# A change to a kernel

A Trainium2 kernel in raw Bass. Each change is traced through the code before it is run; then its result is given, and at the end why.

## The inputs

From the reference program:

~~~python
D_MODEL = 1024
BATCH = 1
SEQ = 1024
DEPTH = 1
DEC_BATCH = 1
DEC_SEQ = 64
PAST_LEN = 1024
CHUNK = 64
WINDOW = 128
WINDOW_CHUNKS = WINDOW // CHUNK
HEAD_DIM = 64
ATTN_HEADS = 8
KV_HEADS = 2
ATTN_GROUP = ATTN_HEADS // KV_HEADS
RET_HEADS = 8
RET_HEAD_DIM = 64
ATTN_WIDTH = ATTN_HEADS * HEAD_DIM
KV_WIDTH = KV_HEADS * HEAD_DIM
RET_WIDTH = RET_HEADS * RET_HEAD_DIM
MIX_WIDTH = ATTN_WIDTH + RET_WIDTH
IN_WIDTH = ATTN_WIDTH + 2 * KV_WIDTH + 4 * RET_WIDTH
PEER_HEADS = 8
PEER_KEYS = 128
PEER_EXPERTS = PEER_KEYS * PEER_KEYS
PEER_QDIM = 256
PEER_HALF = PEER_QDIM // 2
PEER_TOPK = 16
PEER_BLOCK = 128
EPS = 1e-6
NEG_INF = -1e30
kernel_name = "hymba_swa_retention_peer_stream_step"
_drawn_inputs = setup_inputs
def setup_inputs(seed: int = 0) -> dict:
    key = jax.random.key(seed)
    ks = jax.random.split(key, 18)
    f32 = jnp.float32
    nrm = lambda k, shape, scale: jax.random.normal(k, shape, f32) * scale
    return {
        "x_prompt": nrm(ks[0], (BATCH, SEQ, D_MODEL), 1.0),
        "x_sample": nrm(ks[1], (DEC_BATCH, DEC_SEQ, D_MODEL), 1.0),
        "cache_attn_k": nrm(ks[2], (DEPTH, DEC_BATCH, WINDOW, KV_HEADS, HEAD_DIM), 1.0),
        "cache_attn_v": nrm(ks[3], (DEPTH, DEC_BATCH, WINDOW, KV_HEADS, HEAD_DIM), 1.0),
        "state_ret": nrm(ks[4], (DEPTH, DEC_BATCH, RET_HEADS, RET_HEAD_DIM, RET_HEAD_DIM), 1.0),
        "attn_norm_g": 1.0 + nrm(ks[5], (DEPTH, D_MODEL), 0.01),
        "w_in": nrm(ks[6], (DEPTH, D_MODEL, IN_WIDTH), D_MODEL ** -0.5),
        "attn_sinks": nrm(ks[7], (DEPTH, ATTN_HEADS), 0.5),
        "ret_norm_g": 1.0 + nrm(ks[8], (DEPTH, RET_WIDTH), 0.01),
        "w_out": nrm(ks[9], (DEPTH, MIX_WIDTH, D_MODEL), MIX_WIDTH ** -0.5),
        "ffn_norm_g": 1.0 + nrm(ks[10], (DEPTH, D_MODEL), 0.01),
        "peer_w_q": nrm(ks[11], (DEPTH, D_MODEL, PEER_HEADS * PEER_QDIM), D_MODEL ** -0.5),
        "peer_sub_keys": nrm(ks[12], (DEPTH, PEER_HEADS, 2, PEER_KEYS, PEER_HALF), PEER_HALF ** -0.5),
        "peer_u": nrm(ks[13], (DEPTH, PEER_EXPERTS, D_MODEL), D_MODEL ** -0.5),
        "peer_v": nrm(ks[14], (DEPTH, PEER_EXPERTS, D_MODEL), 0.5),
        "final_norm_g": 1.0 + nrm(ks[15], (D_MODEL,), 0.01),
    }
def setup_inputs(seed=0):
    import zlib
    import numpy as np
    out = dict(_drawn_inputs(seed))
    spreads = {}
    factors = {'attn_sinks': 77.236, 'ret_norm_g': 55.908, 'final_norm_g': 187.697, 'ffn_norm_g': 20.294}
    for name, (base, spread) in spreads.items():
        noise = np.random.default_rng([zlib.crc32(name.encode()), seed]).standard_normal(out[name].shape)
        drawn = base * np.exp(spread * noise) if base else spread * noise
        out[name] = __import__('jax').numpy.asarray(drawn.astype(out[name].dtype))
    for name, factor in factors.items():
        out[name] = (out[name] * factor).astype(out[name].dtype)
    return out
~~~

## The kernel

This version passes the check below. Parts that the changes do not touch are left out, as marked.

~~~python
from contextlib import ExitStack
import numpy as np
import concourse.bass as bass
from concourse import mybir
ALU = mybir.AluOpType
ACT = mybir.ActivationFunctionType
F32 = mybir.dt.float32
I32 = mybir.dt.int32
U32 = mybir.dt.uint32
AX_X = mybir.AxisListType.X
P = 128
D = 1024
KC = D // P
CHUNK = 64
WINDOW = 128
HD = 64
HEADS = 8
KVH = 2
RH = 8
AW = HEADS * HD
KVW = KVH * HD
RW = RH * HD
IN_W = AW + 2 * KVW + 4 * RW
C_KA, C_VA = AW, AW + KVW
C_QR = AW + 2 * KVW
C_KR, C_VR, C_GT = C_QR + RW, C_QR + 2 * RW, C_QR + 3 * RW
PH = 8
NKEY = 128
TOPK = 16
HC = 2 * PH
EPS = 1e-6
SLOTS = PH * TOPK
PROMPT_BLOCKS = 8
NBLK = PROMPT_BLOCKS + 1
SAMPLE = PROMPT_BLOCKS
MASKED_DIST = 1e30 * 256
WCOLS = 256
N_IN, N_OUT, N_Q = IN_W // WCOLS, D // WCOLS, 2 * PH * 128 // WCOLS
PIECES = N_IN + N_OUT + N_Q
WRING = 3
EARLY = 8
# ... lines 42 to 50 stand in the diff
def u_slots(b):
# ... lines 52 to 68 stand in the diff
    return 2 if b == 0 else next(blocks.index(b) for blocks, _ in PHASES if b in blocks)
def sharing(b):
    return [c for c in range(b + 1) if place(c) == place(b)]
QUAD = 4
PIECE = 16
LEAD = 8
# ... lines 75 to 83 stand in the diff
    vs = [("v", v, k) for k in range(first, min(end, rows(v)))] if v is not None else []
    lead = LEAD if us else 0
    items = [("load", u, 0)] * bool(us) + us[:lead // 2]
    if vs and not first:
        items.append(("spread", v, 0))
    items += us[lead // 2:lead]
    if prev[1] is not None:
        items.append(("final", prev[1], 0))
    if not vs:
        return items + us[lead:] + [("weights", u, 0)]
    at, n = lead, len(vs) // QUAD
    for q in range(n):
# ... lines 96 to 101 stand in the diff
        items += us[at:to]
        if us and at < len(us) == to:
# ... lines 104 to 109 stand in the diff
        items = []
        for seg in segs:
            items += seg_items(prev, seg)
# ... lines 113 to 121 stand in the diff
        for kind, b, k in items:
            if kind == "u":
# ... lines 124 to 129 stand in the diff
    SPARE = 6
    def __init__(self, blocks, items):
        g = len(blocks)
        begun = blocks == PHASES[1][0]
        self.slots = len(items)
        at, self.base = 0.0, {}
# ... lines 136 to 144 left out
        for n, (kind, u, _) in enumerate(items):
# ... lines 146 to 151 left out
    def slot(self, step, n, part=0.0):
        at = self.base[step] + self.width[step] * (n - self.done.get(step, 0) + part)
        n = int(at / self.total * (self.slots - self.SPARE)) if self.slots else 0
        return max([n] + [end for start, end in self.floors if at >= start])
def shape_constants():
# ... lines 157 to 160 left out
    dist = np.where(valid, np.abs(q[:, None] - k[None, :]), MASKED_DIST).astype(np.float32)
    lg = np.log(1.0 - 2.0 ** (-5.0 - np.arange(RH))).astype(np.float32).astype(np.float64)
    scale = HD ** -0.5
    j, i = np.arange(P)[:, None], np.arange(P)[None, :]
    seen = (j // CHUNK) <= (i // CHUNK)
# ... lines 166 to 169 left out
    for h in range(RH):
        g = np.exp(lg[h])
        decay[:, h % 2, h // 2] = np.where(seen, g ** np.abs(i - j), 0.0) * scale
        half = slice(HD * (h % 2), HD * (h % 2) + HD)
        gin[half, h // 2] = g ** (np.arange(P) + 1.0)
        gout[:, 0, h] = g ** (P - 1.0 - np.arange(P)) * scale
# ... lines 176 to 186 stand in the diff
                       new_k_sample, new_v_sample, new_s_sample):
    u_table, v_table = peer_u[0], peer_v[0]
    w_views = [w[0].rearrange("(k p) n -> p k n", p=P) for w in (w_in, w_out, peer_w_q)]
# ... lines 190 to 202 left out
    with ExitStack() as ctx:
        def sb(name, shape, dt=F32):
            return ctx.enter_context(nc.sbuf_tensor(name, shape, dt))
        def sem(name):
            return ctx.enter_context(nc.semaphore(name))
# ... lines 208 to 231 stand in the diff
        proj_of, pq_of = {0: early[:, 0:IN_W]}, {0: early[:, 0:HC * P]}
        for blocks, _ in PHASES[1:]:
            for g, b in enumerate(blocks):
# ... lines 235 to 241 stand in the diff
            assert off[0] <= WORK
            return work[:, off[0] - n:off[0]]
        KW = WINDOW + P
# ... lines 245 to 256 left out
        squares = part(RW)
# ... lines 258 to 265 left out
        best_v = part(PH * TOPK).rearrange("p (h k) -> p h k", k=TOPK)
        top_i = part(HC * TOPK).bitcast(U32).rearrange("p (c k) -> p c k", k=TOPK)
        best_p = part(PH * TOPK).bitcast(U32).rearrange("p (h k) -> p h k", k=TOPK)
        pos_u = part(2 * SLOTS).bitcast(U32).rearrange("p (s n) -> p s n", s=2)
        off[0] = 0
# ... lines 271 to 284 stand in the diff
        g_stat = sb("g_stat", [P, 2, PH])
        u_idx = sb("u_idx", [P, UBUF, SLOTS], I32)
        v_idx = sb("v_idx", [P, VBUF, P], I32)
# ... lines 288 to 299 stand in the diff
        keys_in = sem("keys_in")
        x_landed = [sem(f"x_landed{g}") for g in range(3)]
        w_landed = [sem(f"w_landed{i}") for i in range(WRING)]
        x1_stored = [sem(f"x1_stored{g}") for g in range(3)]
        sample_packed = sem("sample_packed")
        x1_in = sem("x1_in")
        landed = [sem(f"landed{i}") for i in range(RING)]
        y_stored = sem("y_stored")
        side_stored = sem("side_stored")
        vec_step = sem("vec_step")
        act_step = sem("act_step")
        cleared = sem("cleared")
        keys_tr = sem("keys_tr")
# ... lines 313 to 335 left out
        first_experts = sem("first_experts")
        expert_ready = sem("expert_ready")
        expert_tr, expertT_ready = sem("expert_tr"), sem("expertT_ready")
# ... lines 339 to 344 stand in the diff
        block = ctx.enter_context(nc.Block())
        class Threader:
            def __init__(self, item):
                self.item = item
            def phase(self, n):
                blocks, _ = PHASES[n]
                self.pace, self.todo, self.at = Pace(blocks, PLAN[n]), PLAN[n], 0
            def upto(self, n):
                while self.at < min(n, len(self.todo)):
                    self.item(*self.todo[self.at])
                    self.at += 1
            def step(self, name, n, part=0.0):
                self.upto(self.pace.slot(name, n, part))
            def rest(self):
                self.upto(len(self.todo))
        class Chain:
            def __init__(self, eng, own):
                self.eng, self.own, self.count, self.last = eng, own, {}, None
            def put(self, ins, signal=None):
                signal = signal or self.own
                ins.then_inc(signal, 1)
                self.count[signal.name] = self.count.get(signal.name, 0) + 1
                self.last = (signal, self.count[signal.name])
            def settle(self):
                self.eng.wait_ge(*self.last)
# ... lines 370 to 382 stand in the diff
                b0, G = blocks[0], len(blocks)
                m = n - WRING
                if m < 0 and b0:
                    sp.wait_ge(q_done, N_Q * b0)
                elif 0 <= m < N_IN:
                    sp.wait_ge(in_done, N_IN * b0 + (m + 1) * G)
                elif N_IN <= m < N_IN + N_OUT:
                    sp.wait_ge(out_done, N_OUT * b0 + (m - N_IN + 1) * G)
                elif m >= 0:
                    sp.wait_ge(q_done, N_Q * b0 + (m - N_IN - N_OUT + 1) * G)
                sp.dma_start(wbuf[:, n % WRING], w_piece(n)).then_inc(w_landed[n % WRING], 16)
            def stream(blocks, ns):
                b0, G = blocks[0], len(blocks)
                for n in ns:
# ... lines 397 to 407 left out
                    if m == N_IN + N_OUT:
                        for g, b in enumerate(blocks):
                            th.step("norm2", g)
                            T = rows(b)
                            sp.wait_ge(x1_ready, N_OUT * b0 + (N_OUT - 1) * G + g + 1)
# ... lines 413 to 418 stand in the diff
                    sp.wait_ge(h2_ready, users[-2] + 1)
                    sp.wait_ge(x1_stored[g], 16 * (len(users) - 1))
                sp.dma_start(x_of[b][0:rows(b), :], x_rows(b)).then_inc(x_landed[g], 16)
            def store_window_and_state(b):
                T = rows(b)
                sp.wait_ge(proj_ready, N_IN * NBLK)
                for c, old, dst_p, dst_s in ((C_KA, cache_k, new_k_prompt, new_k_sample),
                                             (C_VA, cache_v, new_v_prompt, new_v_sample)):
                    dst = (dst_s if b == SAMPLE else dst_p)[0, 0].rearrange("t h d -> t (h d)")
                    sp.dma_start(dst[WINDOW - T:WINDOW, :], proj_of[b][0:T, c:c + KVW]).then_inc(side_stored, 16)
                    if b == SAMPLE:
                        sp.wait_ge(cache_in, 64)
                        sp.dma_start(dst[0:WINDOW - T, :], old[T:WINDOW, :]).then_inc(side_stored, 16)
                sp.wait_ge(state_ready, b + 1)
                dst = (new_s_sample if b == SAMPLE else new_s_prompt)[0, 0].rearrange("(a e) d f -> e d a f", e=2)
                for e in range(2):
# ... lines 435 to 441 stand in the diff
                G = len(blocks)
                if not G:
                    th.rest()
                    continue
                b0 = blocks[0]
                if b0 == 0:
                    load_x(0)
                    sp.dma_start(const[:], tables).then_inc(consts_in, 16)
                    for t, src in ((g_attn, attn_norm_g[0]), (g_ffn, ffn_norm_g[0]), (g_ret, ret_norm_g[0]),
                                   (sinks, attn_sinks[0]), (g_fin, final_norm_g)):
                        sp.dma_start(t[:], src.partition_broadcast(P)).then_inc(consts_in, 16)
                    sp.dma_start(sims[:, :, :], peer_sub_keys[0].rearrange("h c n d -> n (h c) d")
                                 ).then_inc(keys_in, 16)
                    sp.dma_start(cache_k[:], cache_attn_k[0, 0].rearrange("t h d -> t (h d)")).then_inc(cache_in, 16)
                    sp.dma_start(cache_v[:], cache_attn_v[0, 0].rearrange("t h d -> t (h d)")).then_inc(cache_in, 16)
                    old = state_ret[0, 0].rearrange("(a e) d f -> e d a f", e=2)
                    for e in range(2):
                        half = slice(HD * e, HD * e + HD)
                        sp.dma_start(state_s[half, :, :], old[e]).then_inc(cache_in, 16)
# ... lines 461 to 473 left out
                if blocks[-1] == SAMPLE:
                    th.step("peer", G - 1, 0.98)
                    sp.wait_ge(expert_ready, 2 * NBLK)
                    low, high = slice(0, 64), slice(64, 128)
                    for buf, i, cols in ((u_idx, SAMPLE % UBUF, high), (u_gate, SAMPLE % UBUF, high),
                                         (u_x, SAMPLE % UXBUF, slice(0, D))):
                        width = cols.stop - cols.start
                        sp.dma_start(buf[high, i, 0:width], buf[low, i, cols]).then_inc(sample_packed, 16)
                th.rest()
            sp.wait_ge(y_stored, 16 * NBLK)
            sp.wait_ge(side_stored, 16 * 10)
            for b in (0, PROMPT_BLOCKS - 1, SAMPLE):
                sp.wait_ge(x1_stored[place(b)], 16 * len(sharing(b)))
        @block.gpsimd
        def _(pool):
            pool.memset(spread[:], 0.0).then_inc(cleared, 1)
# ... lines 490 to 501 stand in the diff
                if kind == "u":
                    i, n = b % UBUF, u_before(b) + k
                    if b == 0 and k == 0:
                        pool.wait_ge(first_experts, 1)
                        pool.wait_ge(x1_stored[place(0)], 16)
                    if k == (SLOTS // 2 if b == 0 else 0):
                        pool.wait_ge(expert_ready, 2 * b + 1)
                        if b == SAMPLE:
                            pool.wait_ge(sample_packed, 48)
                    gather(order["u", n], u_table, u_idx[:, i, k:k + 1])
                elif kind == "v":
                    i, n, t = b % VBUF, v_before(b) + k, v_token(b, k)
                    if k == 0:
                        pool.wait_ge(expertT_ready, b + 1)
                    gather(order["v", n], v_table, v_idx[:, i, t:t + 1])
            th = Threader(item)
            for n_phase, (blocks, _) in enumerate(PHASES):
                th.phase(n_phase)
                th.rest()
        @block.scalar
        def _(act):
# ... lines 523 to 543 stand in the diff
                        act.wait_ge(sample_packed, 48)
                    if b:
                        ch.settle()
# ... lines 547 to 552 stand in the diff
                act.wait_ge(weightT_ready, v + 1)
                if n >= 2:
                    act.wait_ge(summed, (n - 1) * PIECE // QUAD)
                else:
                    act.wait_ge(cleared, 3)
# ... lines 558 to 576 stand in the diff
                if ch.last:
                    ch.settle()
                ch.put(nc.scalar.activation(junk[0:T, :], x_of[b][0:T, :], ACT.Square,
                                            accum_out=norm_s[0:T, g:g + 1]), sq)
# ... lines 581 to 584 left out
            def squares_1(blocks):
                for g, b in enumerate(blocks):
                    th.step("norm1", g)
                    act.wait_ge(x_landed[place(b)], 16 * len(sharing(b)))
# ... lines 589 to 597 left out
            def projected(blocks, pieces):
                G = len(blocks)
                for p in pieces:
                    for g, b in enumerate(blocks):
# ... lines 602 to 605 left out
                        dst, src = proj_of[b][0:T, p * WCOLS:(p + 1) * WCOLS], ps[0:T, 2 + m % 2, 0:WCOLS]
                        if p < KVH:
                            dst = proj_of[b][0:T, 0:AW].rearrange("p (j v d) -> p j v d", v=KVH, d=HD)[:, :, p, :]
                            src = src.rearrange("p (j d) -> p j d", d=HD)
                        ch.put(copy(dst, src), proj_ready)
            th = Threader(item)
            for n_phase, (blocks, _) in enumerate(PHASES):
# ... lines 613 to 631 left out
                for g, b in enumerate(blocks):
# ... lines 633 to 657 left out
                    for i in range(4):
                        act.wait_ge(probs_tr, 4 * b + i + 1)
                        src = ps[:, i, :].rearrange("p (h s q) -> p h s q", h=2, s=2)
# ... lines 661 to 693 left out
                if blocks[-1] == SAMPLE:
                    act.wait_ge(side_stored, 16 * 10)
# ... lines 696 to 724 left out
        def _(dve):
            ch = Chain(dve, vec_step)
            v_ = nc.vector
            def item(kind, b, k):
                if kind == "u":
# ... lines 730 to 735 stand in the diff
                n = u_before(u) + k
                if k == 0:
                    dve.wait_ge(ux_ready, u + 1)
                    if u:
                        dve.wait_ge(weight_ready, u)
                row = await_tile(dve, "u", n)
                ch.put(v_.tensor_tensor_reduce(out=row, in0=row, in1=ux_ps, scale=1.0, scalar=0.0,
                                               op0=ALU.mult, op1=ALU.add, accum_out=hidden[:, k:k + 1]), dots_done)
            def weights(u):
# ... lines 745 to 752 left out
                else:
                    ch.put(v_.memset(weight[:], 0.0))
                    ch.settle()
                    for half in (slice(0, 64), slice(64, 128)):
# ... lines 757 to 775 stand in the diff
                                               in1=g_fin[0:T, :], op0=ALU.mult, op1=ALU.mult), y_ready)
            def norm(b, g, sq, ms, sd, gain, out, out_sem):
                T = rows(b)
# ... lines 779 to 784 left out
                def last():
                    ch.put(v_.scalar_tensor_tensor(out=out[0:T, :], in0=x_of[b][0:T, :],
                                                   scalar=norm_s[0:T, 6 + g:7 + g], in1=gain[0:T, :],
                                                   op0=ALU.mult, op1=ALU.mult), out_sem)
# ... lines 789 to 817 left out
            for n_phase, (blocks, _) in enumerate(PHASES):
# ... lines 819 to 826 left out
                for g, b in enumerate(blocks):
# ... lines 828 to 852 left out
                    for e in range(2):
                        dve.wait_ge(ret_done, 2 * b + e + 1)
                        src = ps[0:T, e, :].rearrange("p (a i) -> p a i", i=P)[:, :, 0:T]
# ... lines 856 to 938 left out
                for g, b in enumerate(blocks):
# ... lines 940 to 952 left out
                    for h0, h1 in ((0, PH // 2), (PH // 2, PH)) if b == 0 else ((0, PH),):
# ... lines 954 to 958 left out
                        shape = [T, H, TOPK, TOPK]
# ... lines 960 to 1006 left out
                    if b >= VBUF:
                        dve.wait_ge(summed, quads_before(b - VBUF) + v_quads(b - VBUF))
                    ch.put(v_.tensor_copy(v_idx[:, b % VBUF, 0:T], ps[:, 0, 0:T]), expertT_ready)
                th.rest()
        @block.tensor
        def _(pe):
# ... lines 1013 to 1024 stand in the diff
                tiles = [await_tile(pe, "v", v_before(v) + QUAD * q + i) for i in range(QUAD)]
                for c in range(2):
                    for i, (t, tile) in enumerate(zip(tokens, tiles)):
                        j = 32 * (t // 32)
                        at = 32 * ((QUAD * q + i) % (2 * PIECE)) + 31 - t % 32
                        mm = pe.matmul(ps[j:j + 32, B_ACC + c, :], spread[:, at:at + 32],
                                       tile[:, 512 * c:512 * c + 512], start=(t % 32 == 0),
                                       stop=(t % 32 == 31), skip_group_check=True)
                mm.then_inc(summed, 1)
            def transposed(bank, T, src, count, signal, width=P):
                for c in range(count):
                    mm = pe.transpose(ps[0:width, bank, c * P:c * P + T], src(c), ident[0:T, 0:T])
                mm.then_inc(signal, 1)
# ... lines 1038 to 1056 left out
            def product(grp, name, first, p, m, b, signal):
                n, T = first + p, rows(b)
                pe.wait_ge(w_landed[n % WRING], 16 * (grp * len(range(n % WRING, PIECES, WRING)) + n // WRING + 1))
                for k in range(KC):
                    if k == KC // 2:
                        th.step(name, m, 0.5)
                    mm = pe.matmul(ps[0:T, 2 + m % 2, 0:WCOLS], act_of[b][:, k, 0:T], wbuf[:, n % WRING, k, :],
                                   start=(k == 0), stop=(k == KC - 1))
                mm.then_inc(signal, 1)
# ... lines 1066 to 1068 left out
            for n_phase, (blocks, _) in enumerate(PHASES):
# ... lines 1070 to 1090 left out
                for g, b in enumerate(blocks):
# ... lines 1092 to 1106 left out
                    for h in range(HEADS):
                        half = slice(HD * (h // 4), HD * (h // 4) + HD)
                        c = (h % 2) * KW
                        mm = pe.matmul(ps[0:T, h // 2, c + lo:c + hi], qT[half, h % 4, 0:T], kT_win[half, lo:hi],
# ... lines 1111 to 1114 left out
                    for e in range(2):
                        pe.wait_ge(scores_read, 4 * b + e + 1)
                        half = slice(HD * e, HD * e + HD)
                        for a in range(RH // 2):
                            mm = pe.matmul(ps[0:T, e, a * P:a * P + T], krT[half, a, 0:T], qrT[half, a, 0:T],
# ... lines 1120 to 1232 left out
def kernel(**inputs):
# ... lines 1234 to 1238 left out
    for name, a in feeds:
        arrays[f"in_{name}_dram"] = a
        args.append(nc.dram_tensor(f"in_{name}_dram", a.shape, mybir.dt.from_np(a.dtype), kind="ExternalInput").ap())
    for i, shape in enumerate(_OUTS):
        args.append(nc.dram_tensor(f"out_{i}_dram", shape, F32, kind="ExternalOutput").ap())
# ... lines 1244 to 1246 left out
~~~

## The check

Each version is built for the chip and then run in the instruction-level simulator with its race detector on. The run must end, and the outputs must be finite and agree with the reference within bounds. A version can fail by a data race, a semaphore race, a deadlock, NaN or inf, wrong values, a read of memory that it has not written, or a refusal by the build. The simulator fills memory that was never written with NaN and refuses most reads of bytes that still belong to an earlier tile.

## Change 1, to the kernel above

~~~diff
--- before.py
+++ after.py
@@ -42,9 +42,10 @@
 EARLY_LOADS = EARLY + 2
 UXBUF = 2
 UBUF = 4
-VBUF = 5
+VBUF = 6
+WTBUF = 6
 WORK = 6144
-RING = 14
+RING = 13
 SLOPES = [2.0 ** (-8.0 * (h + 1) / HEADS) for h in range(HEADS)]
 def rows(b):
     return CHUNK if b == SAMPLE else P
@@ -52,17 +53,19 @@
     return SLOTS // 2 if b == SAMPLE else SLOTS
 def u_before(b):
     return SLOTS * b
+DENSE = [3, 4, 5]
+V_AT = {b: i for i, b in enumerate(b for b in range(NBLK) if b not in DENSE)}
 def v_before(b):
-    return P * b
+    return P * V_AT[b]
 def v_token(b, i):
     groups = rows(b) // 32
     return 32 * (i % groups) + i // groups
 PHASES = [
     ([0], []),
     ([1, 2], [(0, None), (None, 0, 0, 64)]),
-    ([3, 4], [(1, 0, 64, 128), (2, 1)]),
-    ([5, 6], [(3, 2), (4, 3)]),
-    ([7, 8], [(5, 4), (6, 5)]),
+    ([3, 4], [(1, 0, 64, 128), (2, 1, 0, 64)]),
+    ([5, 6], [(3, 1, 64, 128), (4, 2, 0, 64)]),
+    ([7, 8], [(5, 2, 64, 128), (6, None)]),
     ([], [(7, 6), (8, 7), (None, 8)]),
 ]
 def place(b):
@@ -75,9 +78,9 @@
 def v_quads(b):
     return rows(b) // QUAD
 def quads_before(b):
-    return P * b // QUAD
+    return v_before(b) // QUAD
 def pieces_before(b):
-    return P * b // PIECE
+    return v_before(b) // PIECE
 def seg_items(prev, seg):
     (u, v), (first, end) = seg[:2], seg[2:] or (0, P)
     us = [("u", u, k) for k in range(u_slots(u))] if u is not None else []
@@ -96,6 +99,8 @@
         items += vs[QUAD * q:QUAD * q + QUAD]
         through = first // QUAD + q
         piece = through // (PIECE // QUAD) + 1
+        if through == v_quads(v) * 3 // 4:
+            items.append(("x1", v, 0))
         if through % (PIECE // QUAD) == 1 and piece * PIECE < rows(v):
             items.append(("spread", v, piece))
         to = min(len(us), lead + -(-len(us) * (q + 1) // n))
@@ -104,6 +109,38 @@
             items.append(("weights", u, 0))
         at = max(at, to)
     return items
+GROUP = 4
+GROUPS = P * len(DENSE) // GROUP
+I2 = NKEY // 2
+PAIRS = I2 // 2
+SESSIONS = [(0, 0), (0, 1), (1, 1), (1, 0)]
+DENSE_SLOTS = PAIRS * len(SESSIONS)
+def dense_items():
+    items = [(0, ("digits", 0, 0))]
+    for n, (half, _) in enumerate(SESSIONS):
+        if n % 2 == 0:
+            items += [(0, ("oh", half, g)) for g in range(2)]
+            for g in range(GROUPS):
+                items.append((1.0, ("build", half, g)))
+                if g + 2 < GROUPS:
+                    items.append((0, ("oh", half, g + 2)))
+        items += [(2.45, ("dense", n, i)) for i in range(PAIRS)]
+        if n % 2 == 0:
+            items.append((0, ("spill", n, 0)))
+    for b in DENSE:
+        items += [(0, ("x1", b, 0)), (0, ("final", b, 0))]
+    return items
+def beside(items, others):
+    share = 0.93 * sum(kind in "uv" for kind, _, _ in items) / sum(n for n, _ in others)
+    out, seen, due, at = [], 0, 0.0, 0
+    for item in items:
+        while at < len(others) and due <= seen:
+            out.append(others[at][1])
+            due += others[at][0] * share
+            at += 1
+        out.append(item)
+        seen += item[0] in "uv"
+    return out + [item for _, item in others[at:]]
 def plan():
     prev, out = (None, None), []
     for _, segs in PHASES:
@@ -113,9 +150,12 @@
             u, v = seg[:2]
             prev = (u, v if v is not None and (seg[3:] or (rows(v),))[0] >= rows(v) else None)
         out.append(items)
-    out[-1].append(("final", prev[1], 0))
+    out[-1] = beside(out[-1], dense_items()) + [("final", prev[1], 0)]
     return out
 PLAN = plan()
+ENDS = [b for items in PLAN for kind, b, _ in items if kind == "final"]
+assert ENDS == [b for items in PLAN for kind, b, _ in items if kind == "x1"] and len(ENDS) == NBLK
+END_AT = {b: n for n, b in enumerate(ENDS)}
 def gather_order():
     order = {}
     for items in PLAN:
@@ -124,6 +164,8 @@
                 order["u", u_before(b) + k] = len(order)
             elif kind == "v":
                 order["v", v_before(b) + k] = len(order)
+            elif kind == "dense":
+                order["d", b * PAIRS + k] = len(order)
     return order
 class Pace:
     NORM, PIECE, ATTN, PEER, BEGUN_PEER = 6, 3.6, 55, 105, 58
@@ -176,11 +218,11 @@
         gout[:CHUNK, 1, h] = g ** (CHUNK - 1.0 - np.arange(CHUNK)) * scale
         gblk[half, 0, h // 2] = g ** P
         gblk[half, 1, h // 2] = g ** CHUNK
-    iota = np.tile(np.arange(TOPK), (P, 1))
+    iota = np.tile(np.arange(P), (P, 1))
     parts = [dist, decay.reshape(P, -1), gin.reshape(P, -1), gout.reshape(P, -1), gblk.reshape(P, -1),
              iota, np.eye(P)]
     return np.concatenate([a.astype(np.float32) for a in parts], axis=1)
-CONST_WIDTHS = [WINDOW + P, RH * P, RH // 2 * P, 2 * RH, RH, TOPK, P]
+CONST_WIDTHS = [WINDOW + P, RH * P, RH // 2 * P, 2 * RH, RH, P, P]
 def hymba_peer_program(nc, x_prompt, x_sample, cache_attn_k, cache_attn_v, state_ret, attn_norm_g, w_in,
                        attn_sinks, ret_norm_g, w_out, ffn_norm_g, peer_w_q, peer_sub_keys, peer_u, peer_v,
                        final_norm_g, tables, y_prompt, y_sample, new_k_prompt, new_v_prompt, new_s_prompt,
@@ -208,24 +250,33 @@
         const = sb("const", [P, sum(CONST_WIDTHS)])
         ends = np.cumsum(CONST_WIDTHS).tolist()
         cv = [const[:, e - w:e] for e, w in zip(ends, CONST_WIDTHS)]
-        dist, ident, iota16 = cv[0], cv[6], cv[5]
+        dist, ident, iota, iota16 = cv[0], cv[6], cv[5], cv[5][:, 0:TOPK]
         decay = cv[1].rearrange("p (e a i) -> p e a i", e=2, a=RH // 2)
         gin = cv[2].rearrange("p (a i) -> p a i", i=P)
         gout = cv[3].rearrange("p (s h) -> p s h", s=2)
         gblk = cv[4].rearrange("p (s a) -> p s a", s=2)
-        g_attn = sb("g_attn", [P, D])
-        g_ffn = sb("g_ffn", [P, D])
+        mixing = sb("mixing", [P, I2 * P * len(DENSE) + D * len(DENSE)])
+        taken = [0]
+        def mix(n):
+            taken[0] += n
+            return mixing[:, taken[0] - n:taken[0]]
+        g_attn, g_ffn, g_ret = mix(D), mix(D), mix(RW)
+        wbuf = mix(WRING * KC * WCOLS).rearrange("p (w k n) -> p w k n", w=WRING, k=KC)
+        keysT = mix(HC * NKEY).rearrange("p (c n) -> p c n", c=HC)
+        x_in = mix(2 * D).rearrange("p (g n) -> p g n", g=2)
+        h_nat = mix(D)
+        actT = mix(2 * KC * P).rearrange("p (g k t) -> p g k t", g=2, k=KC)
+        wide = mix(2 * IN_W)
+        work = mix(WORK)
+        assert taken[0] <= I2 * P * len(DENSE) + D * len(DENSE)
+        denseW = mixing[:, 0:I2 * P * len(DENSE)].rearrange("p (i t) -> p i t", i=I2)
+        dense_sum = mixing[:, I2 * P * len(DENSE):].rearrange("p (j n) -> p j n", j=len(DENSE))
+        one1 = const[:, 0:2 * GROUP * P].rearrange("p (w t i) -> p w t i", w=2, t=GROUP)
+        one2 = const[:, 2 * GROUP * P:2 * GROUP * (P + I2)].rearrange("p (w t i) -> p w t i", w=2, t=GROUP)
         g_fin = sb("g_fin", [P, D])
-        g_ret = sb("g_ret", [P, RW])
         sinks = sb("sinks", [P, HEADS])
-        wbuf = sb("wbuf", [P, WRING, KC, WCOLS])
-        keysT = sb("keysT", [P, HC, NKEY])
         ring = sb("ring", [P, RING, D])
-        x_in = sb("x_in", [P, 2, D])
-        h_nat = sb("h_nat", [P, D])
         u_x = sb("u_x", [P, UXBUF, D])
-        actT = sb("actT", [P, 2, KC, P])
-        wide = sb("wide", [P, 2 * IN_W])
         early = ring[:, 2:5, :].rearrange("p r n -> p (r n)")
         x_of = {0: ring[:, 0, :]}
         act_of = {0: ring[:, 1, :].rearrange("p (k t) -> p k t", t=P)}
@@ -235,7 +286,6 @@
                 x_of[b], act_of[b] = x_in[:, g, :], actT[:, g]
                 proj_of[b] = wide[:, g * IN_W:(g + 1) * IN_W]
                 pq_of[b] = wide[:, g * HC * P:(g + 1) * HC * P]
-        work = sb("work", [P, WORK])
         off = [0]
         def part(n):
             off[0] += n
@@ -271,14 +321,18 @@
         cand = part(PH * TOPK * TOPK).rearrange("p (h n) -> p h n", h=PH)
         onehot = part(PH * TOPK * TOPK).rearrange("p (h k i) -> p h k i", h=PH, k=TOPK)
         junk = work[:, 0:D]
-        cache_kT = sb("cache_kT", [P, WINDOW])
-        kT_win = sb("kT_win", [P, WINDOW + P])
-        v_prev = sb("v_prev", [P, KVW])
-        cache_k = sb("cache_k", [P, KVW])
-        cache_v = sb("cache_v", [P, KVW])
-        state = sb("state", [P, RH // 2, 2 * HD])
-        state_s = sb("state_s", [P, RH // 2, HD])
-        state_p = sb("state_p", [P, RH // 2, HD])
+        carry = sb("carry", [P, 3 * RH * HD + 7 * KVW - RH * HD])
+        held = [0]
+        def keep(n):
+            held[0] += n
+            return carry[:, held[0] - n:held[0]]
+        state = keep(RH * HD).rearrange("p (a f) -> p a f", a=RH // 2)
+        state_s = keep(RH * HD // 2).rearrange("p (a f) -> p a f", a=RH // 2)
+        state_p = keep(RH * HD // 2).rearrange("p (a f) -> p a f", a=RH // 2)
+        cache_kT, kT_win, v_prev = keep(WINDOW), keep(WINDOW + P), keep(KVW)
+        cache_k, cache_v = keep(KVW), keep(KVW)
+        digit_u = carry[:, 0:2 * P * len(DENSE)].bitcast(U32).rearrange("p (s t) -> p s t", s=2)
+        digit = carry[:, 2 * P * len(DENSE):4 * P * len(DENSE)].rearrange("p (s t) -> p s t", s=2)
         stats = sb("stats", [P, 8, HEADS])
         row_max, neg_max, sink_e, den, rden, r_sum, r_var, r_std = (stats[:, i, :] for i in range(8))
         norm_s = sb("norm_s", [P, 8])
@@ -288,12 +342,12 @@
         u_gate = sb("u_gate", [P, UBUF, SLOTS])
         hidden = sb("hidden", [P, SLOTS])
         weight = sb("weight", [P, SLOTS])
-        weightT = sb("weightT", [P, P])
+        weightT = sb("weightT", [P, WTBUF, P])
         spread = sb("spread", [P, 2 * PIECE * 32 + 31])
         x1_v = sb("x1_v", [P, D])
         fin_s = sb("fin_s", [P, 4])
         ps = ctx.enter_context(nc.psum_tensor("ps", [P, 8, 512], F32))
-        B_UX, B_ACC = 4, 6
+        B_W, B_UX, B_ACC = 3, 4, 6
         ux_ps = ps[:, B_UX:B_UX + 2, :].rearrange("p a n -> p (a n)")
         consts_in = sem("consts_in")
         cache_in = sem("cache_in")
@@ -339,6 +393,8 @@
         dots_done = sem("dots_done")
         summed = sem("summed")
         ux_ready = sem("ux_ready")
+        ones_ready, built, w_copied = sem("ones_ready"), sem("built"), sem("w_copied")
+        dense_done, spilled = sem("dense_done"), sem("spilled")
         gelu_ready, weight_ready, weight_tr, weightT_ready, spread_ready = (
             sem("gelu_ready"), sem("weight_ready"), sem("weight_tr"), sem("weightT_ready"), sem("spread_ready"))
         acc_read, fin_ms, fin_sd, y_ready = sem("acc_read"), sem("fin_ms"), sem("fin_sd"), sem("y_ready")
@@ -370,13 +426,21 @@
         following = PHASES[1][0]
         early_h = {3: 0, 6: 1}
         order = gather_order()
-        gathers = {n: kind for kind, n in order.items()}
         def await_tile(eng, kind, n):
             at = order[kind, n]
             eng.wait_ge(landed[at % RING], 16 * (at // RING + 1))
             return ring[:, at % RING, :]
-        def nothing(*_):
-            pass
+        def place_free(eng, at):
+            if at >= RING:
+                kind, n = gathers[at - RING]
+                if kind == "u":
+                    eng.wait_ge(dots_done, n + 1)
+                elif kind == "v":
+                    eng.wait_ge(summed, n // QUAD + 1)
+                else:
+                    eng.wait_ge(dense_done, n + 1)
+        gathers = {at: key for key, at in order.items()}
+        v_pairs = v_table.rearrange("(i n a) d -> i n a d", i=NKEY, a=2)
         @block.sync
         def _(sp):
             def load_piece(blocks, n):
@@ -413,6 +477,14 @@
                             sp.dma_start(x1_dram[b, 0:T, :], x_of[b][0:T, :]).then_inc(x1_stored[place(b)], 16)
                     th.step(name, (m - first) * G + G - 1, 0.5)
                     load_piece(blocks, n)
+            def item(kind, n, i):
+                if kind == "dense":
+                    half, cols = SESSIONS[n]
+                    at = order["d", n * PAIRS + i]
+                    place_free(sp, at)
+                    sp.dma_start(ring[:, at % RING, :].rearrange("p (a n) -> p a n", a=2),
+                                 v_pairs[:, half * PAIRS + i, :, 512 * cols:512 * cols + 512]
+                                 ).then_inc(landed[at % RING], 16)
             def load_x(b):
                 g, users = place(b), sharing(b)
                 if len(users) > 1:
@@ -435,7 +507,7 @@
                     half = slice(HD * e, HD * e + HD)
                     src = state[half, :, half] if b == SAMPLE else state_p[half, :, :]
                     sp.dma_start(dst[e], src).then_inc(side_stored, 16)
-            th = Threader(nothing)
+            th = Threader(item)
             for n_phase, (blocks, _) in enumerate(PHASES):
                 th.phase(n_phase)
                 th.upto(1)
@@ -490,12 +562,7 @@
             pool.memset(weight[:], 0.0).then_inc(cleared, 1)
             pool.memset(state[:, :, :], 0.0).then_inc(cleared, 1)
             def gather(at, table, idx):
-                if at >= RING:
-                    kind, n = gathers[at - RING]
-                    if kind == "u":
-                        pool.wait_ge(dots_done, n + 1)
-                    else:
-                        pool.wait_ge(summed, n // QUAD + 1)
+                place_free(pool, at)
                 pool.indirect_dma_start(ring[:, at % RING, :], None, table,
                                         bass.IndirectOffsetOnAxis(ap=idx, axis=0)).then_inc(landed[at % RING], 16)
             def item(kind, b, k):
@@ -523,21 +590,28 @@
             ch = Chain(act, act_step)
             copy = nc.scalar.copy
             def item(kind, b, k):
-                if kind == "v" and k == 0:
+                if kind == "x1":
                     act.wait_ge(x1_stored[place(b)], 16 * len(sharing(b)))
-                    if b:
-                        act.wait_ge(y_stored, 16 * b)
+                    if END_AT[b]:
+                        act.wait_ge(y_stored, 16 * END_AT[b])
                     act.dma_start(x1_v[0:rows(b), :], x1_dram[b, 0:rows(b), :]).then_inc(x1_in, 16)
                 elif kind == "weights":
                     n = u_slots(b)
                     act.wait_ge(dots_done, u_before(b) + n)
                     ch.put(nc.scalar.activation(hidden[:, 0:n], hidden[:, 0:n], ACT.Gelu), gelu_ready)
                     act.wait_ge(weight_tr, b + 1)
-                    if b:
-                        act.wait_ge(spread_ready, pieces_before(b))
-                    ch.put(copy(weightT[:], ps[:, B_UX, 0:P]), weightT_ready)
+                    if b >= WTBUF:
+                        act.wait_ge(spread_ready, pieces_before(b - WTBUF) + P // PIECE)
+                    ch.put(copy(weightT[:, b % WTBUF, :], ps[:, B_UX, 0:P]), weightT_ready)
                 elif kind == "spread":
                     spread_out(b, k)
+                elif kind == "build":
+                    build(b * GROUPS + k, k)
+                elif kind == "spill":
+                    act.wait_ge(dense_done, PAIRS * (b + 1))
+                    cols = SESSIONS[b][1]
+                    for j in range(len(DENSE)):
+                        ch.put(copy(dense_sum[:, j, 512 * cols:512 * cols + 512], ps[:, j, :]), spilled)
                 elif kind == "load":
                     act.wait_ge(h2_ready, b + 1)
                     if b == SAMPLE:
@@ -547,6 +621,18 @@
                     ch.put(copy(ux_ps, u_x[:, b % UXBUF, :]), ux_ready)
                 elif kind == "final":
                     final(b)
+            def build(n, g):
+                if n == 0:
+                    act.wait_ge(expertT_ready, NBLK)
+                    for b in (0, PROMPT_BLOCKS - 1, SAMPLE):
+                        act.wait_ge(x1_stored[place(b)], 16 * len(sharing(b)))
+                    ch.settle()
+                if n == GROUPS:
+                    act.wait_ge(dense_done, 2 * PAIRS)
+                act.wait_ge(built, n + 1)
+                at = n % 2 * GROUP * I2
+                src = ps[:, B_W, at:at + GROUP * I2].rearrange("p (t i) -> p i t", t=GROUP)
+                ch.put(copy(denseW[:, :, GROUP * g:GROUP * g + GROUP], src), w_copied)
             def spread_out(v, piece):
                 n, groups = pieces_before(v) + piece, rows(v) // 32
                 runs = PIECE // groups
@@ -558,19 +644,19 @@
                 at = n % 2 * PIECE * 32
                 dst = spread[:, at:at + PIECE * 32].rearrange("p (r j c) -> p r j c", j=groups, c=32)[:, :, :, 31]
                 if v != SAMPLE:
-                    src = weightT[:].rearrange("p (j r) -> p r j", j=groups)[:, piece * runs:(piece + 1) * runs, :]
+                    src = weightT[:, v % WTBUF, :].rearrange("p (j r) -> p r j", j=groups)[:, piece * runs:(piece + 1) * runs, :]
                     ch.put(copy(dst, src), spread_ready)
                 else:
                     for half in (slice(0, 64), slice(64, 128)):
-                        src = weightT[half, half].rearrange("p (j r) -> p r j", j=groups)
+                        src = weightT[half, v % WTBUF, half].rearrange("p (j r) -> p r j", j=groups)
                         src = src[:, piece * runs:(piece + 1) * runs, :]
                         w = copy(dst[half], src)
                     ch.put(w, spread_ready)
             def final(v):
                 T = rows(v)
-                act.wait_ge(fin_ms, v + 1)
+                act.wait_ge(fin_ms, END_AT[v] + 1)
                 ch.put(nc.scalar.activation(fin_s[0:T, 2:3], fin_s[0:T, 1:2], ACT.Sqrt), fin_sd)
-                act.wait_ge(y_ready, v + 1)
+                act.wait_ge(y_ready, END_AT[v] + 1)
                 act.dma_start(y_rows(v), x1_v[0:T, :]).then_inc(y_stored, 16)
             def square_sum(b, g, ms, sd, sq):
                 T = rows(b)
@@ -730,6 +816,10 @@
                     dot(b, k)
                 elif kind == "weights":
                     weights(b)
+                elif kind == "digits":
+                    digits()
+                elif kind == "oh":
+                    one_hot(b, k)
                 elif kind == "final":
                     final(b)
             def dot(u, k):
@@ -757,19 +847,53 @@
                         w = v_.tensor_tensor(weight[half, half], hidden[half, 0:64], u_gate[half, i, 0:64],
                                              ALU.mult)
                     ch.put(w, weight_ready)
+            def digits():
+                dve.wait_ge(side_stored, 16 * 10)
+                for j, b in enumerate(DENSE):
+                    cols, src = slice(P * j, P * j + P), v_idx[:, b % VBUF, :].bitcast(U32)
+                    ch.put(v_.tensor_scalar(digit_u[:, 0, cols], src, 7, None, ALU.logical_shift_right))
+                    ch.put(v_.tensor_scalar(digit_u[:, 1, cols], src, NKEY - 1, None, ALU.bitwise_and))
+                ch.settle()
+                ch.put(v_.tensor_copy(digit, digit_u))
+                ch.settle()
+                dve.wait_ge(weightT_ready, DENSE[-1] + 1)
+            def one_hot(half, g):
+                n = half * GROUPS + g
+                if n >= 2:
+                    dve.wait_ge(built, n - 1)
+                t0, shape = GROUP * g, [P, GROUP, P]
+                ch.put(v_.tensor_tensor(one1[:, n % 2], iota.unsqueeze(1).broadcast_to(shape),
+                                        digit[:, 0, t0:t0 + GROUP].unsqueeze(2).broadcast_to(shape), ALU.is_equal))
+                for i in range(GROUP):
+                    t = t0 + i
+                    w = weightT[:, DENSE[t // P] % WTBUF, t % P:t % P + 1]
+                    ch.put(v_.tensor_scalar(one2[:, n % 2, i, :], iota[:, I2 * half:I2 * half + I2],
+                                            digit[:, 1, t:t + 1], w, ALU.is_equal, ALU.mult),
+                           ones_ready if i == GROUP - 1 else None)
             def final(v):
-                T = rows(v)
-                dve.wait_ge(summed, quads_before(v) + v_quads(v))
-                dve.wait_ge(x1_in, 16 * (v + 1))
-                acc = ps[0:T, B_ACC:B_ACC + 2, :].rearrange("p a n -> p (a n)")
-                ch.put(v_.tensor_tensor(x1_v[0:T, :], x1_v[0:T, :], acc, ALU.add))
+                T, n = rows(v), END_AT[v]
+                if v in DENSE:
+                    j = DENSE.index(v)
+                    dve.wait_ge(spilled, 2 * len(DENSE))
+                    dve.wait_ge(x1_in, 16 * (n + 1))
+                    ch.put(v_.tensor_tensor(x1_v[:], x1_v[:], dense_sum[:, j, :], ALU.add))
+                    ch.settle()
+                    dve.wait_ge(dense_done, DENSE_SLOTS)
+                    ch.put(v_.tensor_tensor(x1_v[:, 0:512], x1_v[:, 0:512], ps[:, j, :], ALU.add))
+                    squares, read = dense_sum[:, j, :], None
+                else:
+                    dve.wait_ge(summed, quads_before(v) + v_quads(v))
+                    dve.wait_ge(x1_in, 16 * (n + 1))
+                    acc = ps[0:T, B_ACC:B_ACC + 2, :].rearrange("p a n -> p (a n)")
+                    ch.put(v_.tensor_tensor(x1_v[0:T, :], x1_v[0:T, :], acc, ALU.add))
+                    squares, read = acc, acc_read
                 ch.settle()
-                ch.put(v_.tensor_tensor_reduce(out=acc, in0=x1_v[0:T, :], in1=x1_v[0:T, :], scale=1.0,
+                ch.put(v_.tensor_tensor_reduce(out=squares, in0=x1_v[0:T, :], in1=x1_v[0:T, :], scale=1.0,
                                                scalar=0.0, op0=ALU.mult, op1=ALU.add,
-                                               accum_out=fin_s[0:T, 0:1]), acc_read)
+                                               accum_out=fin_s[0:T, 0:1]), read)
                 ch.settle()
                 ch.put(v_.tensor_scalar(fin_s[0:T, 1:2], fin_s[0:T, 0:1], 1.0 / D, EPS, ALU.mult, ALU.add), fin_ms)
-                dve.wait_ge(fin_sd, v + 1)
+                dve.wait_ge(fin_sd, n + 1)
                 ch.put(v_.reciprocal(fin_s[0:T, 3:4], fin_s[0:T, 2:3]))
                 ch.settle()
                 ch.put(v_.scalar_tensor_tensor(out=x1_v[0:T, :], in0=x1_v[0:T, :], scalar=fin_s[0:T, 3:4],
@@ -1013,12 +1137,40 @@
             def item(kind, b, k):
                 if kind == "v" and k % QUAD == QUAD - 1:
                     quad(b, k // QUAD)
+                elif kind == "build":
+                    build(b * GROUPS + k)
+                elif kind == "dense":
+                    dense(b, k)
                 elif kind == "weights":
                     pe.wait_ge(weight_ready, b + 1)
                     pe.transpose(ps[:, B_UX, 0:P], weight[:], ident).then_inc(weight_tr, 1)
+            def build(n):
+                if n == 0:
+                    pe.wait_ge(expertT_ready, NBLK)
+                pe.wait_ge(ones_ready, n + 1)
+                if n >= 2:
+                    pe.wait_ge(w_copied, n - 1)
+                for i in range(GROUP):
+                    at = (n % 2 * GROUP + i) * I2
+                    mm = pe.matmul(ps[:, B_W, at:at + I2], one1[:, n % 2, i, :], one2[:, n % 2, i, :],
+                                   start=True, stop=True)
+                mm.then_inc(built, 1)
+            def dense(n, i):
+                half, _ = SESSIONS[n]
+                if i == 0:
+                    pe.wait_ge(w_copied, GROUPS * (half + 1))
+                    if n in (1, 3):
+                        pe.wait_ge(spilled, len(DENSE) * (n + 1) // 2)
+                tile = await_tile(pe, "d", n * PAIRS + i)
+                for a in range(2):
+                    for j in range(len(DENSE)):
+                        mm = pe.matmul(ps[:, j, :], denseW[:, 2 * i + a, P * j:P * j + P],
+                                       tile[:, 512 * a:512 * a + 512], start=(n != 2 and i == 0 and a == 0),
+                                       stop=(n != 1 and i == PAIRS - 1 and a == 1))
+                mm.then_inc(dense_done, 1)
             def quad(v, q):
-                if q == 0 and v:
-                    pe.wait_ge(acc_read, v)
+                if q == 0 and V_AT[v]:
+                    pe.wait_ge(acc_read, V_AT[v])
                 if q % (PIECE // QUAD) == 0:
                     pe.wait_ge(spread_ready, pieces_before(v) + q // (PIECE // QUAD) + 1)
                 tokens = [v_token(v, QUAD * q + i) for i in range(QUAD)]
~~~

### Trace

1. Hunks in order.
- Constants: `VBUF` 5→6, `WTBUF` 6, `RING` 14→13.
- `DENSE` and `V_AT` renumber v blocks; `PHASES`, `quads_before` and `pieces_before` follow.
- "x1" items, `dense_items`, `beside`, `ENDS`/`END_AT`, and "d" entries in the gather order.
- iota widened to 128.
- `mixing` pools the phase buffers and is overlaid by `denseW`/`dense_sum`; `one1`/`one2` sit on `const`; `carry` is overlaid by `digit_u`/`digit`.
- `weightT` gets 6 slots; bank 3 becomes `B_W`; five semaphores are added.
- `place_free`, SP dense loads, ACT x1/build/spill, DVE digits/one_hot/final, PE build/dense.

2. Sizes. `mixing` is 64·128·3 + 3072 = 27648 floats. The parts are 1024+1024+512+6144+2048+2048+1024+2048+5632+6144 = 27648, so the assert holds with equality. `carry` is 1536+896−512 = 1920; the kept parts take 1792 and the digits 1536. Net growth per partition: v_idx +512, weightT +2560, ring −4096, const +448, carry +512 = −64 bytes. Space is no issue.

3. Do `one1`/`one2` damage constants still needed? They cover const 0:1536. Widths 256+1024+512+16+8 put iota at 1816 and ident after it. Only dist, decay and part of gin are lost, and these serve attention and retention. `digits` begins with `dve.wait_ge(side_stored, 16 * 10)`, after the last state store.

4. Does the plan assert hold? Weight is 192 + 128·2.45 = 505.6. u/v items number 256+192+64 = 512, so share is 0.9418 and the last due value is 476.16. The dense x1/final items therefore enter at seen = 477. The final segment starts at 448 with final 7; x1 of block 8 follows quad 12, at 448+52 = 500. Both lists read 0,1,2,6,7,3,4,5,8, and the assert passes.

5. Renumbered counts. `V_AT` gives 6→3, 7→4, 8→5. Quad of v=6 waits `acc_read` 3, met by finals 0, 1, 2; v=8 waits 5, met by final 7. Dense finals pass `read = None`, so they do not disturb the count. Split block 1: quad 13 emits spread piece 4 in the first half, and quad 24 emits x1 in the second. `fin_ms`, `fin_sd`, `y_ready`, `x1_in` and `y_stored` all use `END_AT`.

6. Can the dense blocks' weights or indices be overwritten? Blocks 6, 7, 8 take weightT and v_idx slots 0, 1, 2; dense blocks keep 3, 4, 5. Block 6 waits `spread_ready` 8 (all of v 0), block 7 waits 16, block 8 waits 24. The v_idx wait for block 8 needs v 2 summed. That finishes in the first segment of phase 4, well below the pace of the second peer step, though the Pace internals are left out.

7. Overlay writes. ACT's first `build` waits `expertT_ready, NBLK`, the last DVE signal of the peer stage, the three x1 stores, and its own chain; the printed phase-4 code also waits `side_stored`. Those cover SP reads of x and projections, and PE reads that fed DVE. `dense_sum` is the last 3072 floats of work, first written at spill. No printed reader remains.

8. Arithmetic. idx>>7 is i1 and idx&127 is i2. Build makes W[i1,i2] per token with slots as contraction. `v_pairs` row is i1·128 + 2n + a, with n = half·32+i, so i2 = 64·half + 2i + a, matching `denseW[:, 2 * i + a, ...]`. The last trip, half 1, i=31, a=1, gives 127. Two pointer scalars are both F32.

9. Sessions. 0 starts and stops in banks 0–2, and spill 0 waits `dense_done` 32. Session 1 waits `spilled` 3 and starts; 2 continues without start and stops; spill 2 waits 96. Session 3 waits 6 and starts. Final adds `dense_sum` to all columns, then the banks to 0:512 after `dense_done` 128. Column half 1 is complete from the spill, half 0 from spill plus banks. The second half's builds wait `dense_done` 64 before overwriting `denseW`.

10. Ring. `place_free` waits for the consumer at position at−13, and that consumer waited for `landed`; so an SP increment follows the Pool increment of the same semaphore. Tiles are consumed in plan order, and a quad spans four v items with about two dense ones between, below 13. No cycle appears: oh(g+2) waits built g+1, which is earlier in the plan. Every other new wait also points backward.

11. Bank 3. Build n writes half n%2 and waits only `w_copied` ≥ n−1, the copy of n−2. Can ACT's copy of n−1 overlap PE's write of n? The bytes are disjoint (columns 0:256 and 256:512), but the bank and quadrants are the same. The Trainium skill's PSUM page says two engines on one bank and quadrant at once collide even at disjoint columns.

12. How close do they come? Between ones n−1 and ones n, DVE runs 512 fp32 elements (about 0.7 µs), four 64-element ops, and often a 1024-element dot. ACT's copy of 256 is about 0.36 µs. PE is normally held by `ones_ready` until the copy ends. If PE is late on a tile, two ready pairs could run back to back, so the order rests on timing, not on a wait. No byte is both written and read unordered: the same half is guarded by n−1, and `one1` by built n−1.

13. Weighing. Counts, overlays, sums and waits close. The riskiest access is the bank 3 copy beside the next build: same-half reuse is closed by `pe.wait_ge(w_copied, n - 1)`, while sharing of the bank stays open as a possible conflict, not a certain one. The forecast is a pass, with a bank conflict as the main alternative.

Verdict before the run: it passes the check (chance of passing: 60 in 100).

### Result

The version failed with a data race.

~~~text
PsumBankConflict: PSUM bank conflict (core 0): Activation READ(ps) and the earlier PE WRITE(ps) both use PSUM bank 3, partitions 0-31, and nothing orders them: the earlier instruction is PE instruction #3646 and engine Activation is only synchronized with PE instructions through #3642.
Prior Instruction I-20243 :  PE Matmult out=[dt.float32@ps_set+1984:[[4096, 128], [1, 64]]] in=[dt.float32@const_set+1472:[[2072, 128], [1, 64]], dt.float32@const_set+896:[[2072, 128], [1, 128]]] start_tensor_calc=True stop_tensor_calc=True tile_size=(128, 128) tile_position=(0, 0)  update:S[built]++1
Current Instruction I-8964 : ACT TensorCopy wait:S[built]>=1 out=[dt.float32@mixing_set:[[27648, 128], [384, 64], [1, 4]]] in=[dt.float32@ps_set+1536:[[4096, 128], [1, 64], [64, 4]]]  update:S[w_copied]++1
~~~

## Trying a fix

Step 11 found this: `ps_set+1984` is bank 3, column 448, the last matmul of build 1, beside the copy of build 0 at `ps_set+1536`. No bank is spare, so PE build n must wait for `w_copied` to reach n.

~~~diff
--- before.py
+++ after.py
@@ -1149,6 +1149,6 @@
                     pe.wait_ge(expertT_ready, NBLK)
                 pe.wait_ge(ones_ready, n + 1)
-                if n >= 2:
-                    pe.wait_ge(w_copied, n - 1)
+                if n:
+                    pe.wait_ge(w_copied, n)
                 for i in range(GROUP):
                     at = (n % 2 * GROUP + i) * I2
~~~

Build n now starts only after copy n-1 has read bank 3, and copy n still waits `built` n+1, so the two engines alternate there. Copy n-1 precedes build n in the plan, and at n = 96 it needs no later dense work, so no cycle forms. No space or count changes. The remaining risk is a later fault in the dense sessions, spills or finals, hidden until now; their waits trace closed, so a pass is likely. Chance of passing: 80 in 100.

The patched version stopped with an error in the simulator.

~~~text
RuntimeError: Attempt to update semaphore #120 landed6 but it's being used by a software dma
~~~

### A second try, on top of the first

The run no longer reports the bank 3 conflict; another fault that it hid now shows. `landed6` belongs to ring place 6. Pool's `indirect_dma_start` gathers run through software descriptor generation and increment `landed[at % RING]`. The change made SP issue the dense loads with `sp.dma_start(...)` on the same thirteen semaphores, and SP's DMAs are not software ones. The simulator refuses that update although `place_free` orders the loads in time, so step 10's ordering argument does not answer it. The line of the change at fault is the `.then_inc(landed[at % RING], 16)` in SP's `item`. SP's loads need semaphores of their own, one per ring place. `at // RING + 1` counts both kinds together, so `await_tile` must instead count the loads of the tile's own kind at that place.

~~~diff
--- before.py
+++ after.py
@@ -394,4 +394,5 @@
         summed = sem("summed")
         ux_ready = sem("ux_ready")
+        dense_landed = [sem(f"dense_landed{i}") for i in range(RING)]
         ones_ready, built, w_copied = sem("ones_ready"), sem("built"), sem("w_copied")
         dense_done, spilled = sem("dense_done"), sem("spilled")
@@ -429,5 +430,7 @@
         def await_tile(eng, kind, n):
             at = order[kind, n]
-            eng.wait_ge(landed[at % RING], 16 * (at // RING + 1))
+            by_sp = kind == "d"
+            loads = sum((gathers[p][0] == "d") == by_sp for p in range(at % RING, at + 1, RING))
+            eng.wait_ge((dense_landed if by_sp else landed)[at % RING], 16 * loads)
             return ring[:, at % RING, :]
         def place_free(eng, at):
@@ -485,5 +488,5 @@
                     sp.dma_start(ring[:, at % RING, :].rearrange("p (a n) -> p a n", a=2),
                                  v_pairs[:, half * PAIRS + i, :, 512 * cols:512 * cols + 512]
-                                 ).then_inc(landed[at % RING], 16)
+                                 ).then_inc(dense_landed[at % RING], 16)
             def load_x(b):
                 g, users = place(b), sharing(b)
~~~

Each semaphore now has one issuing engine. Before the first dense load the gather count equals `at // RING + 1`, so earlier waits keep their values; later each kind counts only its own loads. Slot reuse stays ordered through `place_free`. The new risks are thirteen more semaphores, likely within the 256 on the core, of which some are reserved, since `landed6` is number 120, though left-out lines declare some, and a fault in the dense sessions that has not yet been reached. A pass is more likely than not. Chance of passing: 77 in 100.

The patched version passed the check.

The run confirms that both refusals are gone; the patched version was not run on a chip. The patch cures the faults: a wait orders the bank and SP's loads have their own semaphores. It gives up the overlap of copy n−1 with build n. "No bank is spare" is too wide: banks 0 to 2 are idle during the first half's builds. Alternate builds could use one there, but session 1's open sums hold them in the second half. The semaphore total was a guess at left-out lines.

## Why change 1 failed

PSUM is guarded by bank and quadrant, as the message and the Trainium skill's PSUM page say. There, simultaneous accesses by two engines to one bank and quadrant raise `PSUM_COLLISION` and spoil reads even at disjoint columns. A chip is harmed whenever the two overlap in time; how often is not run. Before the change there were no builds, so this pair of accesses did not exist.

The second run gave another rule, one of the simulator: a semaphore in use by a software DMA may not be updated by another kind of load, however well the two are ordered. Before the change, in the printed lines, Pool's gathers alone incremented the `landed` semaphores, and SP's threader ran `nothing`.

The trace in hindsight. Step 11 reached the first fault. Step 12 went wrong by setting it aside: "PE is normally held by `ones_ready` until the copy ends." It let estimated durations stand in for an order, although it also said that no wait gives one, and the check fails an unordered pair.

The printed plan weakens even the estimate. `dense_items` emits `("oh", half, g)` for `g in range(2)` before the first build, so DVE prepares the operands of builds 0 and 1 without waiting for any build. PE then needs only `ones_ready` 2 for build 1.

Step 12's "No byte is both written and read unordered" is beside the point, because PSUM is guarded by bank. Step 13 then forecast a pass with this pair still open.

Step 10 looked at the shared `landed` semaphores and asked only whether the increments are ordered. It did not ask which kind of DMA makes each one, and the second run stopped on that. The patched version keeps the order of step 10 and gives SP's loads semaphores of their own. The sizes in step 2, the counts in step 4 and the session sums in step 9 recount correctly.

To carry over. When two engines use one PSUM bank and quadrant, as where a double buffer places both halves there, check that waits order each access by one engine against each access by the other. Do not close that check with estimated durations or disjoint columns. When a second engine starts to load into a shared ring, check also that its DMAs do not update semaphores that software DMAs use.
